# A change to a kernel

A Trainium2 kernel in raw Bass. Each change is traced through the code before it is run; then its result is given, and at the end why.

## The inputs

From the reference program:

~~~python
D_MODEL = 1024
BATCH = 1
SEQ = 512
DEPTH = 2
EPS = 1e-6
CHUNK = 64
HEAD_DIM = 128
HG_HEADS = D_MODEL // 2 // HEAD_DIM
HG_DK = HEAD_DIM
HG_DV = HEAD_DIM
HG_W = HG_HEADS * HG_DK
RET_HEADS = D_MODEL // 2 // HEAD_DIM
RET_DK = HEAD_DIM
RET_DV = HEAD_DIM
RET_W = RET_HEADS * RET_DK
EVEN_SPLITS = (HG_W, HG_W, HG_HEADS * HG_DV, HG_HEADS * HG_DV,
               RET_W, RET_W, RET_HEADS * RET_DV, RET_HEADS * RET_DV)
EVEN_MIX_W = HG_HEADS * HG_DV + RET_HEADS * RET_DV
GLA_HEADS = 4
GLA_K_W = D_MODEL // 2
GLA_V_W = D_MODEL
GLA_DK = GLA_K_W // GLA_HEADS
GLA_DV = GLA_V_W // GLA_HEADS
GLA_RANK = 16
GLA_GATE_NORM = 16.0
ODD_SPLITS = (GLA_K_W, GLA_K_W, GLA_V_W, GLA_V_W, GLA_RANK)
N_EXPERTS = 16
N_GROUPS = 4
EXPERTS_PER_GROUP = N_EXPERTS // N_GROUPS
TOP_K = 2
D_EXPERT = D_MODEL // 2
ROPE_BASE = 10000.0
N_EVEN = (DEPTH + 1) // 2
N_ODD = DEPTH // 2
kernel_name = "hybrid_hgrn2_retnet_gla_grouped_moe_adaln"
_drawn_inputs = setup_inputs
def setup_inputs(seed: int = 0) -> dict:
    key = jax.random.key(seed)
    ks = jax.random.split(key, 24)
    nrm = jax.random.normal
    D = D_MODEL
    return {
        "x": nrm(ks[0], (BATCH, SEQ, D), jnp.float32),
        "c": nrm(ks[1], (BATCH, D), jnp.float32),
        "w_ada": nrm(ks[2], (DEPTH, D, 6 * D), jnp.float32) * (0.5 * D ** -0.5),
        "b_ada": nrm(ks[3], (DEPTH, 6 * D), jnp.float32) * 0.02,
        "norm_mix_w": 1.0 + 0.05 * nrm(ks[4], (DEPTH, D), jnp.float32),
        "norm_ffn_w": 1.0 + 0.05 * nrm(ks[5], (DEPTH, D), jnp.float32),
        "w_in_even": nrm(ks[6], (N_EVEN, D, sum(EVEN_SPLITS)), jnp.float32) * D ** -0.5,
        "hg_lb_logits": 0.1 * nrm(ks[7], (DEPTH + 1, HG_W), jnp.float32),
        "hg_norm_w": 1.0 + 0.05 * nrm(ks[8], (N_EVEN, HG_HEADS * HG_DV), jnp.float32),
        "ret_norm_w": 1.0 + 0.05 * nrm(ks[9], (N_EVEN, RET_HEADS * RET_DV), jnp.float32),
        "w_out_even": nrm(ks[10], (N_EVEN, EVEN_MIX_W, D), jnp.float32) * EVEN_MIX_W ** -0.5,
        "w_in_odd": nrm(ks[11], (N_ODD, D, sum(ODD_SPLITS)), jnp.float32) * D ** -0.5,
        "w_gla_a2": nrm(ks[12], (N_ODD, GLA_RANK, GLA_K_W), jnp.float32) * GLA_RANK ** -0.5,
        "b_gla_a2": 0.02 * nrm(ks[13], (N_ODD, GLA_K_W), jnp.float32),
        "gla_norm_w": 1.0 + 0.05 * nrm(ks[14], (N_ODD, GLA_V_W), jnp.float32),
        "w_out_odd": nrm(ks[15], (N_ODD, GLA_V_W, D), jnp.float32) * GLA_V_W ** -0.5,
        "w_router": nrm(ks[16], (D, N_EXPERTS), jnp.float32) * D ** -0.5,
        "b_router": 0.01 * nrm(ks[17], (N_EXPERTS,), jnp.float32),
        "w_gate": nrm(ks[18], (DEPTH, N_EXPERTS, D, D_EXPERT), jnp.float32) * D ** -0.5,
        "w_up": nrm(ks[19], (DEPTH, N_EXPERTS, D, D_EXPERT), jnp.float32) * D ** -0.5,
        "w_down": nrm(ks[20], (DEPTH, N_EXPERTS, D_EXPERT, D), jnp.float32) * D_EXPERT ** -0.5,
        "final_norm_w": 1.0 + 0.05 * nrm(ks[21], (D,), jnp.float32),
    }
def setup_inputs(seed=0):
    import zlib
    import numpy as np
    out = dict(_drawn_inputs(seed))
    spreads = {}
    factors = {'hg_lb_logits': 25.04, 'b_gla_a2': 8.0, 'gla_norm_w': 2.93}
    for name, (base, spread) in spreads.items():
        noise = np.random.default_rng([zlib.crc32(name.encode()), seed]).standard_normal(out[name].shape)
        drawn = base * np.exp(spread * noise) if base else spread * noise
        out[name] = __import__('jax').numpy.asarray(drawn.astype(out[name].dtype))
    for name, factor in factors.items():
        out[name] = (out[name] * factor).astype(out[name].dtype)
    return out
~~~

## The kernel

This version passes the check below. Parts that the changes do not touch are left out, as marked.

~~~python
from contextlib import ExitStack
import numpy as np
import concourse.bass as bass
from concourse import mybir
F32 = mybir.dt.float32
U32 = mybir.dt.uint32
U8 = mybir.dt.uint8
ALU = mybir.AluOpType
ACT = mybir.ActivationFunctionType
AX = mybir.AxisListType.X
P = 128
D = 1024
S = 512
DEPTH = 2
EPS = 1e-6
NT = S // P
KD = D // P
CHUNK = 64
NCH = S // CHUNK
HEADS = 4
E = 16
GROUPS = 4
EPG = E // GROUPS
DE = D // 2
KE = DE // P
UNIT = 8 * 512
NADA = 6 * D // 512
MAXOVER = 8
NLIST = E + MAXOVER + 2
GLA_RANK = 16
BIG = 100.0
ROUND = 1.5 * 2.0 ** 23
CONST_WIDTHS = [("ident", 128), ("select", 24), ("eps", 1), ("ones", 128), ("tri", 128), ("scanmask", 512),
# ... lines 34 to 36 left out
CONST_AT = {}
NCONST = 0
# ... lines 39 to 41 left out
NFIRST = CONST_AT["eps"][1]
def gamma_powers():
    f32 = np.float32
    lg = np.log1p(-np.exp2(f32(-5.0) - np.arange(HEADS, dtype=f32))).astype(f32)
    return lg.astype(np.float64)
def constants():
    f32 = np.float32
    c = np.zeros((P, NCONST), f32)
    def put(name, v):
        a, b = CONST_AT[name]
        c[:, a:b] = v
# ... lines 53 to 79 left out
    return c, np.tile(m, (1, NT))
ADA_GROUPS = [4, 8, 12]
GATES = {"hg": 0, "rg": 4, "gg0": 0, "gg1": 4}
def core_slots(kinds):
    heads = [(k, h) for k in kinds for h in range(HEADS)]
    out = [[("prep", *heads[0])], [("A", *heads[0]), ("prep", *heads[1])], [("B", *heads[0])]]
    for i, h in enumerate(heads):
        nxt = heads[i + 1] if i + 1 < len(heads) else None
        out.append([("C", *h)] + ([("A", *nxt)] if nxt else []))
        out.append([("D", *h)] + ([("B", *nxt)] if nxt else []) + ([("prep", *heads[i + 2])] if i + 2 < len(heads) else []))
    return out
def needs(step):
    kind, what, h = step
    if kind == "prep":
        return {"ret": [("rq", h), ("rk", h)], "hg": [("hf", h), ("hq", h)], "gla": [("gq", h), ("gk", h)]}[what]
    if kind == "B":
        return [({"ret": "rv", "hg": "hi", "gla": "gv0" if h < 2 else "gv1"}[what], 3)]
    return []
def gate_head(name, g):
    return {"rg": ("D", "ret", g), "hg": ("D", "hg", g), "gg0": ("D", "gla", g // 2), "gg1": ("D", "gla", 2 + g // 2)}[name]
# ... lines 100 to 117 left out
        def pop():
            for step in core.pop(0):
                st.append(step)
                done.add(step)
# ... lines 122 to 164 left out
def number(phases):
    seen = {}
    out = []
    for st in phases:
        ph = []
        for step in st:
            kind = step[0]
            ph.append((step, seen.get(kind, 0)))
            seen[kind] = seen.get(kind, 0) + 1
        out.append(ph)
    return out
FILLS = {"ret": [[0, 1, 2]], "hg": [[0, 1, 2, 3, 4, 5, 6]], "gla": [[0, 1, 2, 3], [4, 5, 6]]}
def update_at(what, c):
    if what == "gla":
        return 4 + c % 4 // 2, c % 2 * 2 * P
    return 4 + c // 4, c % 4 * P
def fills_before(n):
    return sum(len(FILLS[("ret", "hg", "gla")[h // HEADS]]) for h in range(n))
def rot_index(name, g):
    return g + (HEADS if name == "rk" else 0)
W_COLS = {"hq": 0, "hf": 1, "hi": 2, "hg": 3, "rq": 4, "rk": 5, "rv": 6, "rg": 7,
          "gq": 0, "gk": 1, "gv0": 2, "gv1": 3, "gg0": 4, "gg1": 5}
def ring_units(phases):
    out = []
    for layer, st in enumerate(phases):
        units = []
        for step in st:
            u = ("ada", step[1]) if step[0] == "ada" else ("w", step[1]) if step[0] == "proj" else None
            if u and u not in units:
                units.append(u)
        out.append(units)
    return out
class Chain:
    def __init__(self, eng, sem):
        self.eng, self.sem, self.n = eng, sem, 0
    def add(self, ins):
        ins.then_inc(self.sem, 1)
        self.n += 1
    def wait(self):
        self.eng.wait_ge(self.sem, self.n)
    def link(self, ins):
        self.add(ins)
        self.wait()
def keep(eng, reg, value):
    eng.reg_mov(reg, value)
    return eng.snap(reg)
def trunk(nc, x, c, w_ada, b_ada, norm_mix_w, norm_ffn_w, w_in_even, hg_lb_logits, hg_norm_w, ret_norm_w,
# ... lines 212 to 216 left out
    with ExitStack() as ctx:
        def sb(name, shape, dt=F32):
            return ctx.enter_context(nc.sbuf_tensor(name, shape, dt))
        def sem(name):
            return ctx.enter_context(nc.semaphore(name))
        def dram(name, shape, dt=F32):
            return nc.dram_tensor(name, shape, dt, kind="Internal").ap()
        ring = sb("ring", [P, 6, UNIT])
        X = sb("X", [P, NT, D])
        HT = sb("HT", [P, KD, S])
        OT = sb("OT", [P, KD, S])
        XN_EVEN = OT[:, :, :].rearrange("p k s -> p (k s)").rearrange("p (t d) -> p t d", t=NT)
        MX = sb("MX", [P, 6 * 2048])
        SC = ring[:, 4:6, :].rearrange("p a b -> p (a b)")
        C = sb("C", [P, NCONST])
        CM = sb("CM", [P, S], U8)
        VC = sb("VC", [P, 168])
        MOD = sb("MOD", [P, 2 * 48])
        AM = sb("AM", [P, 4, KD])
        WR = sb("WR", [P, KD, E])
        BR = sb("BR", [P, E])
# ... lines 238 to 242 left out
        PS = ctx.enter_context(nc.psum_tensor("PS", [P, 8, 512], F32))
        def K(name):
            a, b = CONST_AT[name]
            return C[:, a:b]
# ... lines 247 to 251 left out
        def sc(n):
            at[0] += n
            assert at[0] <= 2 * UNIT
            return SC[:, at[0] - n:at[0]]
        EB = [sc(512), sc(512)]
        BB = sc(512)
        KTS = sc(512).rearrange("p (i n) -> p i n", i=NT)
        SM = sc(512)
        SQ = sc(1024).rearrange("p (a n) -> p a n", a=2)
        RR = sc(512)
        shared = at[0]
        KB = [sc(512), sc(512)]
        SMR = sc(512)
        STH = sc(1024).rearrange("p (c n) -> p c n", c=8)
        SW = sc(512)
        ACC = [sc(512), sc(512)]
        AR = SW
        at[0] = shared
        STG = sc(2048).rearrange("p (c n) -> p c n", c=8)
        KTG = sc(512).rearrange("p (i n) -> p i n", i=NT)
# ... lines 272 to 274 left out
        KTODD = {"hg": SQ[:, 1, :].rearrange("p (i n) -> p i n", i=NT), "gla": KTG}
        def mx(k, n=1):
            return MX[:, k * 512:(k + n) * 512]
        def four(k):
            return MX[:, k * 512:(k + 4) * 512].rearrange("p (h n) -> p h n", h=4)
        FH, QH, VH, QR, KR_, VR = four(0), four(4), four(8), four(12), four(16), four(20)
        QG, KG, LA = four(0), four(4), four(16)
        VG = MX[:, 8 * 512:16 * 512].rearrange("p (t n) -> p t n", t=NT)
        A2 = MX[0:GLA_RANK, 20 * 512:21 * 512]
        GA = MX[0:GLA_RANK, 21 * 512:22 * 512]
        WT = MX[:, 22 * 512:22 * 512 + KD * GLA_RANK].rearrange("p (k n) -> p k n", k=KD)
        GBM, DGM = mx(20, 2), mx(22, 2)
        GBE, DGE = mx(0, 2), mx(2, 2)
        JT = mx(4)
        LT = MX[0:E, 4 * 512:5 * 512]
        JUNK = mx(13, 2)
        FW = mx(22, 2)
        XN = [XN_EVEN, mx(5, 8).rearrange("p (t d) -> p t d", t=NT)]
        CZ = mx(20)[:, 0:7 * KD].rearrange("p (k n) -> p k n", k=KD)
        HOT = [mx(16).rearrange("p (i n) -> p i n", i=NT), mx(17).rearrange("p (i n) -> p i n", i=NT)]
        COUNT = mx(15)[:, 0:P]
        G = [mx(5, 2), mx(7, 2)]
        GT = [mx(9, 2).rearrange("p (k n) -> p k n", k=KD), mx(11, 2).rearrange("p (k n) -> p k n", k=KD)]
        SG = mx(13)
        AA = mx(14)
        AT = mx(15).rearrange("p (k n) -> p k n", k=KE)
        Y = [mx(16, 2), mx(18, 2)]
        YG = [[mx(5, 2), mx(7, 2)], [mx(9, 2), mx(11, 2)]]
        RT = MX[:, 20 * 512:24 * 512].rearrange("p (n i e) -> p n i e", n=32, i=NT)
        ZERO = mx(22, 2)
        CMF = mx(8)
# ... lines 306 to 381 left out
        gb_psum = sem("gb_psum")
        gb_ready = sem("gb_ready")
        logits_done = sem("logits_done")
        logits_shifted = sem("logits_shifted")
# ... lines 386 to 402 left out
        def unit_slot(layer, key):
            n = units[layer].index(key)
            return n % 4, 16 * (n // 4 + 1)
        def expert_rows(w, l, e, rows):
            flat = w.rearrange("l e r n -> (l e r) n")
            base = e * rows + l * E * rows
            return flat[bass.ds(base, rows), :].rearrange("(k p) n -> p k n", p=P)
        ADA_SRC = [w_ada[a // NADA, :, (a % NADA) * 512:(a % NADA) * 512 + 512].rearrange("(k p) n -> p k n", p=P)
                   for a in range(DEPTH * NADA)]
        def unit_source(layer, key):
            if key[0] == "ada":
                return ADA_SRC[key[1]]
            name = key[1]
            if name.startswith("wo"):
                w = (w_out_even if layer == 0 else w_out_odd)[0]
                col = int(name[2])
            else:
                w = (w_in_even if layer == 0 else w_in_odd)[0]
                col = W_COLS[name]
            return w[:, col * 512:col * 512 + 512].rearrange("(k p) n -> p k n", p=P)
        def hT_bank(i):
            return 4 if i % 2 == 0 else 2
        def used_after(layer, key):
            last = None
            for step, n in phases[layer]:
                if key[0] == "ada" and step == ("ada", key[1]):
                    last = (ada_acc, n + 1) if n >= ADA_GROUPS[0] else (ada_col, n + 1)
                if key[0] == "w" and step[0] == "proj" and step[1] == key[1]:
                    last = (proj_done, n + 1)
            return last
        LAST_CORE = [8, 12]
        EXPERT = [("gateA", w_gate, D, 0, 0), ("upA", w_up, D, 0, 1), ("downA", w_down, DE, 0, 2),
                  ("gateB", w_gate, D, 1, 3), ("upB", w_up, D, 1, 4), ("downB", w_down, DE, 1, 5)]
        @block.sync
        def _(sp):
            regs = [sp.alloc_register(f"sp_r{k}") for k in range(9)]
            last_pair = odd = None
            for l in range(DEPTH):
# ... lines 441 to 477 left out
                if l == 1:
                    sp.wait_ge(gb_ready, 3)
                    sp.dma_start(FW, final_norm_w.rearrange("(o n) -> o n", o=1).to_broadcast([P, D])).then_inc(fw_in, 16)
                def weights(i0, b):
                    expert = sp.value_load(ctrl[0:1, bass.ds(i0 * 2 + (4 + b), 1)], min_val=0, max_val=E - 1)
                    vals = [keep(sp, regs[3 * b], i0 * 2 + (b + 1)), keep(sp, regs[3 * b + 1], i0 * 4 + (2 * b + 2))]
                    for (name, w, rows, _, s), (done, v) in zip(
                            EXPERT[3 * b:3 * b + 3],
                            ((m[l]["gate_done"], vals[0]), (m[l]["up_done"], vals[1]), (m[l]["down_done"], vals[0]))):
                        src = expert_rows(w, l, expert, rows)
                        sp.wait_ge(done, v)
                        view = slot_down[s] if rows == DE else slot[s]
                        sp.dma_start(view, src).then_inc(m[l][name], 16)
# ... lines 491 to 511 left out
                def gather(b):
                    pool.indirect_dma_start(G[b], None, xn_dram[l],
                                            bass.IndirectOffsetOnAxis(ap=cur[:, b:b + 1], axis=0)
                                            ).then_inc(ml["rows_gatheredA" if b == 0 else "rows_gatheredB"], 16)
# ... lines 516 to 571 left out
        def _(act):
# ... lines 573 to 588 left out
            def row_norm(n, i):
                if n == 0:
                    act.wait_ge(x_in, 16)
                else:
                    act.wait_ge(x_tile, NT * (n - 1) + i + 1)
                me.link(a(JUNK, X[:, i, :], ACT.Square, accum_out=stat[:, 0, i:i + 1]))
                a(stat[:, 1, i:i + 1], stat[:, 0, i:i + 1], ACT.Sqrt, bias=K("eps"), scale=1.0 / D).then_inc(root_ready, 1)
            def to_hT(n, i):
                shift = (n // 2) * 48 + (n % 2) * 24
                if n % 2:
                    act.wait_ge(xn_ready, NT * n + i + 1)
                    act.dma_start(xn_dram[n // 2][i * P:(i + 1) * P, :], XN[1][:, i, :]).then_inc(xn_stored, 16)
                act.wait_ge(am_ready, n + 1)
                act.wait_ge(hT_psum, NT * n + i + 1)
                for k in range(4):
                    ins = a(HT[:, k, i * P:(i + 1) * P], PS[:, hT_bank(i), k * P:(k + 1) * P], ACT.Identity,
                            bias=MOD[:, shift + k:shift + k + 1], scale=AM[:, n, k:k + 1])
                ins.then_inc(hT_act, 1)
            def gate_rows(n):
                act.wait_ge(gb_psum, n + 1)
                GB = GBM if n % 2 == 0 else GBE
                for half in range(2):
                    ins = a(GB[:, half * 512:half * 512 + 512], PS[:, 4 + half, :], ACT.Copy)
                    if half == 0:
                        me.add(ins)
                ins.then_inc(gb_ready, 1)
            for l in range(DEPTH):
                for (kind, *arg), n in phases[l]:
# ... lines 617 to 660 left out
                    elif kind == "prep":
# ... lines 662 to 668 left out
                        F = FH if what == "hg" else LA
# ... lines 670 to 713 left out
                def rows_out(b, v):
                    act.wait_ge(ml["rowsT_done"], v)
                    for k in range(4):
                        ins = a(GT[b][:, k, :], PS[:, 0, k * P:(k + 1) * P], ACT.Identity,
                                bias=MOD[:, shift + k:shift + k + 1], scale=AM[:, n_, k:k + 1])
                    ins.then_inc(ml["gt_act"], 1)
                rows_out(0, 1)
                def one_list(i, b):
                    i2 = keep(act, regs[0], i * 2)
                    i4 = keep(act, regs[1], i * 4)
                    act.wait_ge(ml["gate_done"], i2 + (b + 1))
                    a(SG, PS[:, 2, :], ACT.Silu).then_inc(ml["silu_done"], 1)
                    rows_out(1 - b, i4 + (2 * b + 3))
                    for f in range(2):
                        act.wait_ge(ml["prodT_done"], i4 + (2 * b + f + 1))
                        a(AT[:, 2 * f:2 * f + 2, :],
                          PS[:, 5, f * 256:(f + 1) * 256].rearrange("p (k n) -> p k n", k=2),
                          ACT.Copy).then_inc(ml["prodT_copied"], 1)
# ... lines 732 to 747 left out
        def took(layer, name, g):
            n = next(k for step, k in phases[layer] if step == ("proj", name, g))
            return taken[n % 2], n // 2 + 1
        @block.vector
        def _(dve):
# ... lines 753 to 758 left out
            L = VC[:, 136:148].rearrange("p (r h) -> p r h", r=3)
# ... lines 760 to 772 left out
            def modulation_scale(n):
                base = (n // 2) * 48 + (n % 2) * 24
                w = VC[:, 96 + 16 * (n % 2) + KD * (n // 2):][:, 0:KD]
                stt(AM[:, n, :], MOD[:, base + KD:base + 2 * KD], 1.0, w, ALU.add, ALU.mult).then_inc(am_ready, 1)
            def to_hT(n, i):
                shift = (n // 2) * 48 + (n % 2) * 24
                dve.wait_ge(am_ready, n + 1)
                dve.wait_ge(hT_psum, NT * n + i + 1)
                for k in range(4, KD):
                    ins = ts(HT[:, k, i * P:(i + 1) * P], PS[:, hT_bank(i) + 1, (k - 4) * P:(k - 3) * P],
                             AM[:, n, k:k + 1], MOD[:, shift + k:shift + k + 1], ALU.mult, ALU.add)
                ins.then_inc(hT_dve, 1)
            def row_norm(n, i):
                dve.wait_ge(root_ready, NT * n + i + 1)
                me.link(v.reciprocal(stat[:, 3, i:i + 1], stat[:, 1, i:i + 1]))
                ts(XN[n % 2][:, i, :], X[:, i, :], stat[:, 3, i:i + 1], None, ALU.mult).then_inc(xn_ready, 1)
            def final_norm(i):
                dve.wait_ge(root_ready, NT * 4 + i + 1)
                me.link(v.reciprocal(stat[:, 3, i:i + 1], stat[:, 1, i:i + 1]))
                stt(XN[0][:, i, :], X[:, i, :], stat[:, 3, i:i + 1], FW, ALU.mult, ALU.mult).then_inc(fin_ready, 1)
            def gate_diagonals(n):
                gate = (n // 2) * 48 + (n % 2) * 24 + 16
                DG = DGM if n % 2 == 0 else DGE
                for j in range(KD):
                    ins = ts(DG[:, j * P:(j + 1) * P], ident, MOD[:, gate + j:gate + j + 1], None, ALU.mult)
                    if j < KD - 1:
                        me.add(ins)
                ins.then_inc(diag_ready, 1)
            def decays(F, K_, Q, h, b, qscale):
                me.link(v.tensor_tensor_scan(BB, K("scanmask"), F[:, h, :], 0.0, ALU.mult, ALU.add))
                B3 = BB.rearrange("p (c n) -> p c n", c=NCH)
                mid = B3[:, :, CHUNK // 2 - 1:CHUNK // 2]
                me.add(v.tensor_copy(smal[:, b, 0, :].unsqueeze(2), mid))
                me.link(v.tensor_copy(smal[:, b, 3, :].unsqueeze(2), B3[:, :, CHUNK - 1:CHUNK]))
                me.add(tt(smal[:, b, 2, :], smal[:, b, 3, :], smal[:, b, 0, :], ALU.subtract))
                tt(F[:, h, :].rearrange("p (c n) -> p c n", c=NCH), B3, mid.to_broadcast([P, NCH, CHUNK]),
                   ALU.subtract).then_inc(mid_ready, 1)
            def decayed(F, K_, Q, b, qscale):
                c3 = lambda t: t.rearrange("p (c n) -> p c n", c=NCH)
                me.add(stt(Q, Q, qscale, EB[b], ALU.mult, ALU.mult))
                me.link(tt(K_, K_, F, ALU.mult))
                me.add(tt(c3(EB[b]), c3(Q), smal[:, b, 1, :].unsqueeze(2).to_broadcast([P, NCH, CHUNK]), ALU.mult))
                tt(c3(F), c3(K_), smal[:, b, 2, :].unsqueeze(2).to_broadcast([P, NCH, CHUNK]),
                   ALU.mult).then_inc(qk_ready, 1)
                me.wait()
            gates_seen = 0
            for l in range(DEPTH):
# ... lines 820 to 825 left out
                for (kind, *arg), n in phases[l]:
# ... lines 827 to 872 left out
                    elif kind == "proj":
                        name, g = arg
                        bank = PS[:, n % 2, :]
                        if name in ("rq", "rk"):
                            Q = (QR if name == "rq" else KR_)[:, g, :]
# ... lines 878 to 894 left out
                        elif name in ("wo0", "wo1"):
                            u = int(name[2])
                            dve.wait_ge(proj_done, n + 1)
                            dve.wait_ge(gb_ready, 2 * l + 1)
                            if u == 1 and g:
                                dve.wait_ge(x_tile, 2 * NT * l + g)
# ... lines 901 to 910 left out
                    elif kind == "prep":
# ... lines 912 to 920 left out
                        elif what == "hg":
                            F = FH[:, h, :]
# ... lines 923 to 948 left out
                    elif kind == "B":
# ... lines 950 to 952 left out
                        ST = STG if what == "gla" else STH
# ... lines 954 to 957 left out
                            for j, c_ in enumerate(cs):
                                bank_, col = update_at(what, c_)
                                u_ = PS[:, bank_, col:col + width]
                                if c_ == 0:
                                    ins = v.tensor_copy(ST[:, 1, :], u_)
                                else:
                                    dec = float(gamma[h]) if what == "ret" else smal[:, b, 3, c_:c_ + 1]
                                    ins = stt(ST[:, c_ + 1, :], ST[:, c_, :], dec, u_, ALU.mult, ALU.add)
                                if j < len(cs) - 1:
                                    me.link(ins)
                            ins.then_inc(states_ready, 1)
                            dve.wait_ge(states_ready, fb + f + 1)
                    elif kind == "D":
                        what, h = arg
                        dve.wait_ge(o_rstd, n + 1)
                        nh = 2 if what == "gla" else 1
                        for d in range(nh):
                            k = {"ret": 4 + h, "hg": h, "gla": 2 * h + d}[what]
                            ins = tt(OT[:, k, :], PS[:, 6 + d, :], RR, ALU.mult)
                            if d < nh - 1:
                                me.add(ins)
                        ins.then_inc(o_stored, 1)
                        n_core = n + 1
                n_ = 2 * l + 1
                ml = m[l]
                t = lambda k: RT[:, k, :, :]
                bc = lambda s_: s_.unsqueeze(2).to_broadcast([P, NT, E])
                LG, PR, SEL, TMP, OH1, OH2, SLE, MM, RK = (t(k) for k in range(9))
                red = lambda o, i_, op: v.tensor_reduce(o, i_, AX, op)
                sm_ = lambda k: small[:, k, :]
                dve.wait_ge(logits_done, l + 1)
                dve.wait_ge(cols_in, 32)
                lg = PS[:, 3, 0:NT * E].rearrange("p (i e) -> p i e", i=NT)
                me.link(red(sm_(0), lg, ALU.max))
                tt(LG, lg, bc(sm_(0)), ALU.subtract).then_inc(logits_shifted, 1)
                dve.wait_ge(logits_exp, l + 1)
                me.link(red(sm_(0), LG, ALU.add))
                me.link(v.reciprocal(sm_(1), sm_(0)))
                me.link(tt(PR, LG, bc(sm_(1)), ALU.mult))
                me.link(tt(SEL, PR, BR[:, :].unsqueeze(1).to_broadcast([P, NT, E]), ALU.add))
                g16 = lambda ap: ap.rearrange("p i (g e) -> p (i g) e", g=GROUPS)
                GSC = RT[:, 9, 0, :]
                GEQ = RT[:, 9, 1, :]
                GPN = RT[:, 9, 2, :]
                gi = lambda ap: ap.rearrange("p (i g) -> p i g", i=NT)
                me.link(red(GSC, g16(SEL), ALU.max))
                me.link(red(sm_(2), gi(GSC), ALU.max))
                bg = lambda s_: s_.unsqueeze(2).to_broadcast([P, NT, GROUPS])
                me.link(tt(gi(GEQ), gi(GSC), bg(sm_(2)), ALU.is_ge))
                me.link(stt(gi(GEQ), gi(GEQ), -BIG, K("iota_g_big").unsqueeze(1).to_broadcast([P, NT, GROUPS]),
                            ALU.mult, ALU.add))
                me.link(red(sm_(3), gi(GEQ), ALU.min))
                me.link(tt(gi(GSC), gi(GEQ), bg(sm_(3)), ALU.is_equal))
                me.link(ts(GPN, GSC, -1.0, 1e30, ALU.add, ALU.mult))
                b16 = lambda ap: ap.unsqueeze(2).to_broadcast([P, NT * GROUPS, EPG])
                me.link(tt(g16(SEL), g16(SEL), b16(GSC), ALU.mult))
                me.link(tt(g16(SEL), g16(SEL), b16(GPN), ALU.add))
                def pick(OH, s_):
                    me.link(red(sm_(s_), SEL, ALU.max))
                    me.link(tt(TMP, SEL, bc(sm_(s_)), ALU.is_ge))
                    me.link(stt(TMP, TMP, -BIG, K("iota_e_big").unsqueeze(1).to_broadcast([P, NT, E]), ALU.mult, ALU.add))
                    me.link(red(sm_(s_), TMP, ALU.min))
                    me.link(tt(OH, TMP, bc(sm_(s_)), ALU.is_equal))
                pick(OH1, 4)
                me.link(stt(SEL, OH1, -3e38, SEL, ALU.mult, ALU.add))
                pick(OH2, 5)
                tt(MM, OH1, OH2, ALU.add).then_inc(picks_ready, 1)
                for OH, o_ in ((OH1, 6), (OH2, 7)):
                    me.link(tt(TMP, PR, OH, ALU.mult))
                    me.link(red(sm_(o_), TMP, ALU.add))
                me.link(tt(sm_(8), sm_(6), sm_(7), ALU.add))
                me.link(v.reciprocal(sm_(9), sm_(8)))
                me.add(tt(sm_(6), sm_(6), sm_(9), ALU.mult))
                me.add(tt(sm_(7), sm_(7), sm_(9), ALU.mult))
                me.link(v.tensor_tensor_scan(COUNT, ones, ones, 0.0, ALU.mult, ALU.add))
                dve.wait_ge(ranks_done, l + 1)
                me.add(v.tensor_copy(rowt[:, 0, :], PS[:, 3, NT * E:NT * E + E]))
                me.link(v.tensor_copy(RK, PS[:, 3, 0:NT * E].rearrange("p (i e) -> p i e", i=NT)))
                me.link(stt(TMP, RK, 1.0, MM, ALU.add, ALU.mult))
                for e in range(2):
                    ins = tt(HOT[e], TMP[:, :, e:e + 1].to_broadcast([P, NT, P]),
                             COUNT.unsqueeze(1).to_broadcast([P, NT, P]), ALU.is_equal)
                    if e == 0:
                        me.add(ins)
                ins.then_inc(hot_ready, 1)
                me.link(ts(rowt[:, 1, :], rowt[:, 0, :], float(P), None, ALU.is_gt))
                me.link(stt(rowt[:, 1, :], rowt[:, 0, :], float(2 * P), rowt[:, 1, :], ALU.is_gt, ALU.add))
                me.link(stt(rowt[:, 1, :], rowt[:, 0, :], float(3 * P), rowt[:, 1, :], ALU.is_gt, ALU.add))
                me.link(v.tensor_tensor_scan(rowt[:, 2, :], ones[:, 0:E], rowt[:, 1, :], 0.0, ALU.mult, ALU.add))
                me.link(v.memset(ctrlf[:, :], 0.0))
                me.link(v.tensor_copy(ctrlf[:, 2:2 + E], K("iota_e")))
                cmp8 = RT[:, 10:12, :, :].rearrange("p a i e -> p (a i) e")
                me.link(tt(cmp8, rowt[:, 2:3, :].to_broadcast([P, MAXOVER, E]),
                           K("iota_j").unsqueeze(2).to_broadcast([P, MAXOVER, E]), ALU.is_le))
                over = ctrlf[:, 2 + E:2 + E + MAXOVER]
                me.link(red(over, cmp8, ALU.add))
                me.link(ts(over, over, float(E - 1), None, ALU.min))
                total = rowt[:, 2, E - 1:E]
                for k in range(2, MAXOVER, 2):
                    me.link(stt(ctrlf[:, 0:1], total, float(k), ctrlf[:, 0:1], ALU.is_ge, ALU.add))
                me.link(stt(ctrlf[:, 1:2], ctrlf[:, 0:1], -2.0, total, ALU.mult, ALU.add))
                me.link(ts(ctrlf[:, 0:1], ctrlf[:, 0:1], float(E // 2 - 1), None, ALU.add))
                v.tensor_copy(ctrl[:, :], ctrlf[:, :]).then_inc(ctrl_ready, 1)
                dve.wait_ge(first_ids, l + 1)
                v.tensor_copy(cur[:, :], PS[:, 2, 0:2]).then_inc(first_rows, 1)
                me.link(tt(rowt[:, 3, :], rowt[:, 2, :], rowt[:, 1, :], ALU.subtract))
                me.link(tt(rowt[:, 3, :], rowt[:, 3, :], K("iota_e"), ALU.subtract))
                me.link(ts(rowt[:, 3, :], rowt[:, 3, :], float(E - 1), float(P), ALU.add, ALU.mult))
                me.link(ts(TMP, RK, float(P), None, ALU.is_ge))
                me.link(tt(TMP, TMP, rowt[:, 3:4, :].to_broadcast([P, NT, E]), ALU.mult))
                me.link(tt(SLE, TMP, RK, ALU.add))
                me.link(stt(SLE, K("iota_e").unsqueeze(1).to_broadcast([P, NT, E]), float(P), SLE, ALU.mult, ALU.add))
                for OH, k in ((OH1, 0), (OH2, 1)):
                    me.link(tt(TMP, SLE, OH, ALU.mult))
                    me.link(red(sm_(10 + k), TMP, ALU.add))
                both = small[:, 10:12, :]
                nlist = small[:, 2:4, :]
                me.link(ts(nlist, both, 0.5 - P / 2, 1.0 / P, ALU.add, ALU.mult))
                me.link(ts(nlist, nlist, ROUND, None, ALU.add))
                me.link(ts(nlist, nlist, -ROUND, None, ALU.add))
                me.link(ts(nlist, nlist, float(1 - P * NLIST), None, ALU.mult))
                me.add(v.tensor_copy(slots[:, :, :], both))
                stt(places[:, :, :], both, float(NLIST), nlist, ALU.mult, ALU.add).then_inc(slots_ready, 1)
                dve.wait_ge(ctrl_ready, l + 1)
                pairs = dve.value_load(ctrl[0:1, 0:1], min_val=E // 2 - 1, max_val=(E + MAXOVER) // 2 - 1) + 1
                odd = dve.value_load(ctrl[0:1, 1:2], min_val=0, max_val=1)
                odd_reg = dve.alloc_register(f"dve_odd{l}")
                dve.reg_mov(odd_reg, odd)
                regs = [dve.alloc_register(f"dve{l}_r{k}") for k in range(4)]
                shift = l * 48 + 24
                def rows_out(b, val):
                    dve.wait_ge(ml["rowsT_done"], val)
                    for k in range(4, KD):
                        ins = ts(GT[b][:, k, :], PS[:, 1, (k - 4) * P:(k - 3) * P], AM[:, n_, k:k + 1],
                                 MOD[:, shift + k:shift + k + 1], ALU.mult, ALU.add)
                    ins.then_inc(ml["gt_dve"], 1)
                rows_out(0, 2)
                dve.wait_ge(gb_ready, n_ + 1)
                v.memset(start[:, :], 0.0).then_inc(ml["y_ready"], 2)
                def one_list(i, b):
                    i2 = keep(dve, regs[0], i * 2)
                    i4 = keep(dve, regs[1], i * 4)
                    i16 = keep(dve, regs[2], i * 16 + 16)
                    rows_out(1 - b, i4 + (2 * b + 4))
                    for f in range(2):
                        dve.wait_ge(ml["silu_done"], i2 + (b + 1))
                        dve.wait_ge(ml["up_done"], i4 + (2 * b + f + 1))
                        tt(AA[:, f * 256:(f + 1) * 256], SG[:, f * 256:(f + 1) * 256], PS[:, 3 + f, 0:256],
                           ALU.mult).then_inc(ml["prod_done"], 1)
                    dve.wait_ge(ml["down_done"], i2 + (b + 1))
                    dve.wait_ge(ml["y_storedA" if b == 0 else "y_storedB"], i16)
                    for h_ in range(2):
                        tt(Y[b][:, h_ * 512:h_ * 512 + 512], PS[:, 6 + h_, :], GBE[:, h_ * 512:h_ * 512 + 512],
                           ALU.mult).then_inc(ml["y_ready"], 1)
                with dve.Fori(0, pairs) as i:
                    for b in range(2):
                        one_list(i, b)
                with dve.If_ne(odd_reg, 0):
                    one_list(pairs, 0)
                if l == 0:
                    modulation_scale(n_ + 1)
                else:
                    dve.wait_ge(fw_in, 16)
                for i in range(NT):
                    for k in range(2):
                        q = 2 * (i % 2) + k
                        dve.wait_ge(yg_in[q], 16 * (2 * l + i // 2 + 1))
                        ins = stt(X[:, i, :], YG[i % 2][k], sm_(6 + k)[:, i:i + 1], X[:, i, :], ALU.mult, ALU.add)
                        if k == 0:
                            me.link(ins)
                        else:
                            ins.then_inc(x_tile, 1)
                    if i:
                        if l == 1:
                            final_norm(i - 1)
                        else:
                            row_norm(n_ + 1, i - 1)
                            if i >= 2:
                                to_hT(n_ + 1, i - 2)
                if l == 0:
                    row_norm(n_ + 1, NT - 1)
                    to_hT(n_ + 1, NT - 2)
                    to_hT(n_ + 1, NT - 1)
                else:
                    final_norm(NT - 1)
        @block.tensor
        def _(pe):
            mm = nc.tensor.matmul
            pe.wait_ge(firsts_in, 16)
            pe.wait_ge(rows_in, 16 * 9)
            nc.tensor.transpose(PS[:, 0, 0:128], rows1, ident)
            nc.tensor.transpose(PS[:, 0, 128:168], rows2[0:40, :], ident[0:40, 0:40]).then_inc(rowsT, 1)
            pe.wait_ge(rows_copied, 1)
            def to_hT(n, i):
                pe.wait_ge(xn_ready, NT * n + i + 1)
                if i >= 2:
                    pe.wait_ge(hT_act, NT * n + i - 1)
                    pe.wait_ge(hT_dve, NT * n + i - 1)
                elif n % 2:
                    if i == 0:
                        pe.wait_ge(gb_ready, n)
                    else:
                        pe.wait_ge(o_rstd, LAST_CORE[n // 2])
                        pe.wait_ge(keys_copied, LAST_CORE[n // 2])
                for k in range(KD):
                    ins = nc.tensor.transpose(PS[:, hT_bank(i) + k // 4, (k % 4) * P:(k % 4 + 1) * P],
                                              XN[n % 2][:, i, k * P:(k + 1) * P], ident)
                ins.then_inc(hT_psum, 1)
            def hT_complete(n, i):
                pe.wait_ge(hT_act, NT * n + i + 1)
                pe.wait_ge(hT_dve, NT * n + i + 1)
            def gate_rows(n):
                pe.wait_ge(diag_ready, n + 1)
                if n % 2:
                    pe.wait_ge(gb_ready, n)
                pe.wait_ge(states_ready, fills_before(LAST_CORE[n // 2]))
                DG = DGM if n % 2 == 0 else DGE
                for half in range(2):
                    ins = mm(PS[:, 4 + half, :], ones, DG[:, half * 512:half * 512 + 512], start=True, stop=True)
                ins.then_inc(gb_psum, 1)
            sums, scores = 0, 0
            for l in range(DEPTH):
                for (kind, *arg), n in phases[l]:
                    if kind == "ht":
                        to_hT(*arg)
                        if tuple(arg) == (0, NT - 1):
                            hT_complete(*arg)
                    elif kind == "logits":
                        n_, i = arg
                        hT_complete(n_, i)
                        pe.wait_ge(cols_in, 32)
                        for k in range(KD):
                            ins = mm(PS[0:E, 6, i * P:(i + 1) * P], WR[:, k, :], HT[:, k, i * P:(i + 1) * P],
                                     start=k == 0, stop=k == KD - 1)
                        if i == NT - 1:
                            ins.then_inc(logitsT_done, 1)
                    elif kind == "adacol":
                        a_ = arg[0]
                        g_ = next(g for g in range(3) if a_ < sum(ADA_GROUPS[:g + 1]))
                        r, count = a_ - sum(ADA_GROUPS[:g_]), ADA_GROUPS[g_]
                        if g_:
                            pe.wait_ge(ada_stored, g_)
                        if g_ == 0:
                            pe.wait_ge(cz_ready, 1)
                            s, val = unit_slot(l, ("ada", a_))
                            pe.wait_ge(unit_in[l][s], val)
                            for k in range(KD // 2):
                                mm(PS[0:count, 7, :], CZ[:, k, 3 - r:3 - r + count], slot[s][:, k, :],
                                   start=r == 0 and k == 0, stop=False, skip_group_check=True)
                        pe.wait_ge(ada_acc, a_ + 1)
                        mm(PS[0:count, 7, :], K("select")[:, 12 - r:12 - r + count], ACC[a_ % 2],
                           start=r == 0 and g_ > 0, stop=r == count - 1, skip_group_check=True).then_inc(ada_col, 1)
                    elif kind == "adaT":
                        g_ = arg[0]
                        count = ADA_GROUPS[g_]
                        pe.wait_ge(ada_copied, g_ + 1)
                        for j in range(4):
                            ins = nc.tensor.transpose(PS[:, 7, 16 * j:16 * j + count], AR[0:count, j * P:(j + 1) * P],
                                                      ident[0:count, 0:count])
                        ins.then_inc(ada_T, 1)
                    elif kind == "low":
                        pe.wait_ge(tail_in, 32)
                        for k in range(KD):
                            ins = mm(PS[0:GLA_RANK, 7, :], WT[:, k, :], HT[:, k, :], start=k == 0, stop=k == KD - 1)
                        ins.then_inc(low_done, 1)
                    elif kind == "lowz":
                        h = arg[0]
                        pe.wait_ge(low_copied, 1)
                        if h >= 2:
                            pe.wait_ge(low_biased, h - 1)
                        mm(PS[:, 4 + h % 2, :], A2[:, h * P:(h + 1) * P], GA, start=True, stop=True).then_inc(low_z, 1)
                    elif kind == "proj":
                        name, g = arg
                        bank = PS[:, n % 2, :]
                        s, val = unit_slot(l, ("w", name))
                        if g == 0:
                            pe.wait_ge(unit_in[l][s], val)
                        if n >= 2:
                            pe.wait_ge(taken[n % 2], n // 2)
                        if name == "wo0" and g == 0:
                            for name_ in (("rg", "hg") if l == 0 else ("gg0", "gg1")):
                                for g_ in (2, 3):
                                    pe.wait_ge(*took(l, name_, g_))
                        for k in range(KD):
                            if name[0:2] == "wo":
                                lhs, rhs = OT[:, k, g * P:(g + 1) * P], slot[s][:, k, :]
                            elif name in ("rv", "hi", "gv0", "gv1"):
                                lhs, rhs = HT[:, k, g * P:(g + 1) * P], slot[s][:, k, :]
                            else:
                                lhs, rhs = slot[s][:, k, g * P:(g + 1) * P], HT[:, k, :]
                            ins = mm(bank, lhs, rhs, start=k == 0, stop=k == KD - 1)
                        ins.then_inc(proj_done, 1)
                    elif kind == "A":
                        what, h = arg
                        Qs = {"ret": QR, "hg": QH, "gla": QG}[what][:, h, :]
                        Ks = {"ret": KR_[:, h, :], "hg": KB[n % 2], "gla": KG[:, h, :]}[what]
                        Kd = {"ret": KR_, "hg": FH, "gla": LA}[what][:, h, :]
                        pe.wait_ge(qk_ready, n + 1)
                        scores += 1
                        if sums:
                            pe.wait_ge(o_rstd, sums)
                        if n:
                            pe.wait_ge(masked, n)
                            pe.wait_ge(keys_copied, n)
                        for i in range(NT):
                            sl = slice(i * P, (i + 1) * P)
                            ins = mm(PS[:, 2, sl], Ks[:, sl], Qs[:, sl], start=True, stop=True)
                        ins.then_inc(scores_done, 1)
                        for i in range(NT):
                            sl = slice(i * P, (i + 1) * P)
                            ins = nc.tensor.transpose(PS[:, 3, sl], Kd[:, sl], ident)
                        ins.then_inc(keysT_done, 1)
                    elif kind == "B":
                        what, h = arg
                        pe.wait_ge(keys_copied, n + 1)
                        for g in (2, 3):
                            pe.wait_ge(*took(l, needs(("B", what, h))[0][0], g))
                        fb = fills_before(n)
                        if n:
                            pe.wait_ge(states_ready, fb)
                        V = {"ret": VR, "hg": VH, "gla": VG}[what]
                        width = 256 if what == "gla" else 128
                        for f, cs in enumerate(FILLS[what]):
                            if f:
                                pe.wait_ge(states_ready, fb + f)
                            for j, c_ in enumerate(cs):
                                if what == "ret":
                                    keys, i = KTS, c_
                                else:
                                    keys, i = (KTODD[what] if c_ % 2 else KTS), c_ // 2
                                bank_, col = update_at(what, c_)
                                ins = mm(PS[:, bank_, col:col + width], keys[:, i, :],
                                         V[:, i, h * width:(h + 1) * width], start=True, stop=True)
                            ins.then_inc(u_done, 1)
                    elif kind == "C":
                        what, h = arg
                        pe.wait_ge(masked, n + 1)
                        pe.wait_ge(states_ready, fills_before(n + 1))
                        if n:
                            pe.wait_ge(o_stored, n)
                        if what == "gla" and h == 0:
                            pe.wait_ge(low_copied, 1)
                        V = {"ret": VR, "hg": VH, "gla": VG}[what]
                        mask = SMR if what == "ret" else SM
                        ST = STG if what == "gla" else STH
                        width = 256 if what == "gla" else 128
                        step_ = P if what == "ret" else CHUNK
                        for d in range(width // P):
                            o_ = PS[:, 6 + d, :]
                            for i in range(NT):
                                sl = slice(i * P, (i + 1) * P)
                                mm(o_[:, sl], V[:, i, h * width + d * P:h * width + (d + 1) * P], mask[:, sl],
                                   start=i == 0, stop=False, skip_group_check=True)
                            for c_ in range(1, S // step_):
                                sl = slice(c_ * step_, (c_ + 1) * step_)
                                ins = mm(o_[:, sl], ST[:, c_, d * P:(d + 1) * P], EB[n % 2][:, sl], start=False,
                                         stop=c_ == S // step_ - 1, skip_group_check=True)
                        ins.then_inc(o_done, 1)
                    elif kind == "D":
                        what, h = arg
                        nh = 2 if what == "gla" else 1
                        sums += 1
                        pe.wait_ge(masked, scores)
                        sq = sum(2 if k >= 2 * HEADS else 1 for k in range(n + 1))
                        pe.wait_ge(o_squared, sq)
                        for d in range(nh):
                            ins = mm(PS[:, 2, :], ones, SQ[:, d, :], start=d == 0, stop=d == nh - 1)
                        ins.then_inc(o_sum, 1)
                    elif kind == "gb":
                        gate_rows(arg[0])
                n_ = 2 * l + 1
                ml = m[l]
                pe.wait_ge(logitsT_copied, l + 1)
                for i in range(NT):
                    ins = nc.tensor.transpose(PS[:, 3, i * E:(i + 1) * E], LT[:, i * P:(i + 1) * P], ident[0:E, 0:E])
                ins.then_inc(logits_done, 1)
                pe.wait_ge(picks_ready, l + 1)
                MM = RT[:, 7, :, :]
                mm(PS[:, 3, 0:NT * E].rearrange("p (i e) -> p i e", i=NT), K("tri"), MM, start=True, stop=False,
                   skip_group_check=True)
                for j in range(NT):
                    rest = NT - j
                    ins = mm(PS[:, 3, (j + 1) * E:(NT + 1) * E].rearrange("p (i e) -> p i e", i=rest), ones,
                             RT[:, 7, j:j + 1, :].to_broadcast([P, rest, E]), start=False, stop=j == NT - 1,
                             skip_group_check=True)
                ins.then_inc(ranks_done, 1)
                pe.wait_ge(hot_ready, l + 1)
                for e in range(2):
                    for i in range(NT):
                        ins = mm(PS[:, 2, e:e + 1], HOT[e][:, i, :], K("tokid")[:, i:i + 1], start=i == 0, stop=i == NT - 1)
                ins.then_inc(first_ids, 1)
                pe.wait_ge(ctrl_ready, l + 1)
                pairs = pe.value_load(ctrl[0:1, 0:1], min_val=E // 2 - 1, max_val=(E + MAXOVER) // 2 - 1) + 1
                odd = pe.value_load(ctrl[0:1, 1:2], min_val=0, max_val=1)
                odd_reg = pe.alloc_register(f"pe_odd{l}")
                pe.reg_mov(odd_reg, odd)
                regs = [pe.alloc_register(f"pe{l}_r{k}") for k in range(4)]
                def rows_in_T(b):
                    for k in range(KD):
                        ins = nc.tensor.transpose(PS[:, k // 4, (k % 4) * P:(k % 4 + 1) * P],
                                                  G[b][:, k * P:(k + 1) * P], ident)
                        if k % 4 == 3:
                            ins.then_inc(ml["rowsT_done"], 1)
                pe.wait_ge(ml["rows_gatheredA"], 16)
                rows_in_T(0)
                pe.wait_ge(slots_ready, l + 1)
                pe.wait_ge(first_rows, l + 1)
                pe.wait_ge(gb_ready, n_ + 1)
                def one_list(i, b):
                    i1 = keep(pe, regs[0], i * 16 + 16)
                    i2 = keep(pe, regs[1], i * 2)
                    i4 = keep(pe, regs[2], i * 4)
                    gate, up, down = slot[3 * b], slot[3 * b + 1], slot_down[3 * b + 2]
                    ab = "AB"[b]
                    pe.wait_ge(ml["gate" + ab], i1)
# ... lines 1373 to 1383 left out
                    def products_T(f):
                        for q in (2 * f, 2 * f + 1):
                            ins = nc.tensor.transpose(PS[:, 5, q * P:(q + 1) * P], AA[:, q * P:(q + 1) * P], ident)
                        ins.then_inc(ml["prodT_done"], 1)
# ... lines 1388 to 1417 left out
_INS = ["x", "c", "w_ada", "b_ada", "norm_mix_w", "norm_ffn_w", "w_in_even", "hg_lb_logits", "hg_norm_w",
        "ret_norm_w", "w_out_even", "w_in_odd", "w_gla_a2", "b_gla_a2", "gla_norm_w", "w_out_odd", "w_router",
        "b_router", "w_gate", "w_up", "w_down", "final_norm_w"]
def kernel(**inputs):
# ... lines 1422 to 1426 left out
    for name, a in [(n, inputs[n]) for n in _INS] + [("consts", table), ("cmask", mask)]:
        a = np.ascontiguousarray(a)
        arrays[f"in_{name}"] = a
        args.append(nc.dram_tensor(f"in_{name}", a.shape, mybir.dt.from_np(a.dtype), kind="ExternalInput").ap())
    args.append(nc.dram_tensor("out_0", (1, S, D), F32, kind="ExternalOutput").ap())
# ... lines 1432 to 1435 left out
~~~

## The check

Each version is built for the chip and then run in the instruction-level simulator with its race detector on. The run must end, and the outputs must be finite and agree with the reference within bounds. A version can fail by a data race, a semaphore race, a deadlock, NaN or inf, wrong values, a read of memory that it has not written, or a refusal by the build. The simulator fills memory that was never written with NaN and refuses most reads of bytes that still belong to an earlier tile. The race detector takes semaphore waits and drains, with what follows from them, as order. Queue order serves between TensorE's matmuls and transposes, except in the row-tile case below; on another engine it does not order a compute instruction's write after an earlier compute instruction's read, whatever the distance. It also counts as data races, when nothing orders them, two engines on one PSUM bank and 32-partition quadrant, reads included; two matmuls from different row tiles of one tiling mode into one bank and quadrant; and two Pool instructions in which different Q7 cores both read or both write the same 16 partitions, the cores being counted from each operand's start partition. A wait on an engine's compute instruction covers its earlier compute instructions. Most reads of SBUF or PSUM bytes last written under another tensor's name are refused, padding included.

## Change 1, to the kernel above

~~~diff
--- before.py
+++ after.py
@@ -1169,7 +1169,7 @@
             def gate_rows(n):
                 pe.wait_ge(diag_ready, n + 1)
                 if n % 2:
-                    pe.wait_ge(gb_ready, n)
+                    pe.wait_ge(gb_ready, n + 1)
                 pe.wait_ge(states_ready, fills_before(LAST_CORE[n // 2]))
                 DG = DGM if n % 2 == 0 else DGE
                 for half in range(2):
~~~

### Trace

1. The diff has one hunk, in the tensor engine's `gate_rows(n)`. For odd `n`, `pe.wait_ge(gb_ready, n)` becomes `pe.wait_ge(gb_ready, n + 1)`. It touches the semaphore `gb_ready` and, behind it, `diag_ready`, `gb_psum`, PSUM banks 4 and 5, and the buffers `DGM`, `DGE`, `GBM`, `GBE`. No shape or index moves.

2. Who increments `gb_ready`? The printed increment is in the scalar engine's `gate_rows(n)`: it begins with `act.wait_ge(gb_psum, n + 1)`, copies `PS[:, 4 + half, :]` into `GB` for two halves, and ends with `ins.then_inc(gb_ready, 1)`. The `if half == 0: me.add(ins)` sends the first copy's increment to the chain's semaphore. So each call adds exactly one to `gb_ready`, and call `n` does so after `gb_psum` has reached `n + 1`.

3. Who increments `gb_psum`? The tensor engine's `gate_rows(n)`, on its last matmul: `ins.then_inc(gb_psum, 1)`, after the waits. One per call.

4. Values call by call. The other users give the numbering: `dve.wait_ge(gb_ready, 2 * l + 1)` at `wo0`/`wo1` needs the mixer gate (n = 0 for layer 0, n = 2 for layer 1), and `dve.wait_ge(gb_ready, n_ + 1)` with `n_ = 2 * l + 1` needs the expert gate (n = 1, 3). `sp.wait_ge(gb_ready, 3)` before loading `FW` over `mx(22, 2)`, which is `DGM`, agrees with call n = 2 having finished. Four calls give final counts of 4 for each semaphore.

5. First trip, n = 0: `n % 2` is 0, the changed line is skipped. The matmuls run, `gb_psum` = 1, the scalar engine copies, `gb_ready` = 1.

6. Second trip, n = 1: `pe.wait_ge(diag_ready, 2)`, then the changed line asks for `gb_ready` >= 2. At this point `gb_ready` is 1. The second increment comes from the scalar call n = 1, which first waits for `gb_psum` >= 2. The second `gb_psum` increment is on the matmul that stands after the changed wait in the same tensor queue. Before the change the wait asked for 1, which the scalar call n = 0 supplies, protecting banks 4 and 5 from being rewritten while that call reads them.

7. Could another increment of `gb_ready` fill the gap? The name is created by `gb_ready = sem("gb_ready")`. All other printed uses are waits: `sp` (3), `dve` (2 * l + 1 and `n_ + 1`), `pe` in `to_hT` (`gb_ready, n`) and in `one_list`'s preamble (`gb_ready, n_ + 1`). If an unseen line added one more, the existing thresholds would run one ahead of the copies they stand for: `gb_ready` 2 would be met before `GBE` is written, and the vector engine's `Y` product reads `GBE` after that wait. The thresholds fit exactly one increment per scalar call.

8. Is the n = 1 call reached at all? `schedule` is partly left out, but `elif kind == "gb": gate_rows(arg[0])` is the route, and layer 0's list section waits `pe.wait_ge(gb_ready, n_ + 1)` = 2 on the same tensor queue. So some call must deliver the second copy before the lists, and only n = 1 can, since the scalar call n = 1 writes `GBE`. The tensor call n = 1 must therefore stand in the stream.

9. Could the two calls run in another order, with n = 1 first? Then `wait_ge(gb_ready, 2)` would stand with at most fewer increments behind it, so it blocks equally. The odd call also waits `diag_ready` >= 2, after both sets of diagonals. No order helps, since the awaited increment depends on a later instruction of the waiting queue; the Trainium skill describes each engine as its own instruction stream with its own program counter, synchronised only through semaphores, so the tensor stream does not go past the wait.

10. Middle effect: the scalar queue stalls in its n = 1 call on `gb_psum` >= 2, the vector engine later at `gb_ready` >= 2, and the sync engine at 3. Trip n = 3 would ask 4 against 3 in the same way, but is never reached.

11. Would something else fail earlier? The changed wait only lengthens an order; work before it is that of the passing version, so no race, bad read or value appears ahead of the stall. The shape rules for the build are untouched, and the wait value is a plain integer.

12. Weighing: the cycle tensor wait → `gb_ready` 2 → scalar copy → `gb_psum` 2 → tensor matmul after the wait closes on every schedule at n = 1. The forecast is that the run stops without ending, a deadlock.

Verdict before the run: it deadlocks (chance of passing: 2 in 100).

### Result

The version deadlocked.

~~~text
DeadlockException: Deadlock detected!
simulate(): machine quiescent with 11 timeline(s) still parked — deadlock:
  Core 0: ACT waits for PE, PE waits for ACT.
  The program has branches, so an instruction said to be still to come may never run.
  Core 0: ACT is stuck at I-1395 (Activation, kernel.py:611): gb_psum (Sem171) is 1 and must be >= 2. PE I-4587 (Matmult, kernel.py:1176) would add 1, but comes 2 instructions after I-4585, where PE is stuck; 2 more instructions would add to it.
  Core 0: PE is stuck at I-4585 (EventSemaphore, just before kernel.py:1176): gb_ready (Sem172) is 1 and must be >= 2. ACT I-1396 (Activation, kernel.py:611) would add 1, but comes 1 instruction after I-1395, where ACT is stuck; 2 more instructions would add to it.
  Core 0: DVE is stuck at I-2671 (EventSemaphore, just before kernel.py:903): proj_done (Sem143) is 33 and must be >= 34. PE I-4596 (Matmult, kernel.py:1248) would add 1, but comes 10 instructions after I-4585, where PE is stuck; 38 more instructions would add to it.
  Core 0: SP is stuck at I-114 (DMACopy, kernel.py:463): proj_done (Sem143) is 33 and must be >= 36. PE I-4596 (Matmult, kernel.py:1248) would add 1, 
~~~

## Trying a fix

Step 6 found this fault: the tensor queue holds at `gb_ready` 1, wanting 2, ahead of its own `gb_psum` increment, which the scalar copy needs. The bank guard needs `n`; the change's stronger wait for `n + 1` must follow the matmuls. The same slip stands nowhere else.

~~~diff
--- before.py
+++ after.py
@@ -1170,5 +1170,5 @@
                 pe.wait_ge(diag_ready, n + 1)
                 if n % 2:
-                    pe.wait_ge(gb_ready, n + 1)
+                    pe.wait_ge(gb_ready, n)
                 pe.wait_ge(states_ready, fills_before(LAST_CORE[n // 2]))
                 DG = DGM if n % 2 == 0 else DGE
@@ -1176,4 +1176,6 @@
                     ins = mm(PS[:, 4 + half, :], ones, DG[:, half * 512:half * 512 + 512], start=True, stop=True)
                 ins.then_inc(gb_psum, 1)
+                if n % 2:
+                    pe.wait_ge(gb_ready, n + 1)
             sums, scores = 0, 0
             for l in range(DEPTH):
~~~

Before the matmuls the wait asks for 1 or 3, which the preceding scalar call supplies; after `gb_psum` rises, the wait for 2 or 4 can be met. The message shows the scalar engine already parked at that copy, so nothing earlier holds it for n = 1. The remaining risk is layer 1, n = 3, where a left-out scalar step might need later tensor work; the shared phase order makes that unlikely. No counts change. Chance of passing: 95 in 100.

The patched version passed the check.

The run confirms that the program ends and agrees with the reference, layer 1's n = 3 included, which the try's guess at left-out scalar steps had left open; it was not run on a chip. The first hunk restores the original line and so cures the deadlock; alone it gives back the starting kernel, which passes the check. The second adds more order than needed, since the starting kernel passes without it; it holds later tensor work until the scalar copies are done. The second hunk was not tested alone.

## Why change 1 failed

The rule comes from the code's order of waits and increments: a queue cannot wait for an increment that depends on a later instruction of its own. Before the change, threshold `n` asked only that the previous gate's copies out of banks 4 and 5 were done, and those rest on matmuls already issued. A chip would hang too (not run): the Trainium skill's page "Debugging Trainium Hangs" lists an unsatisfiable set of semaphore waits as a cause.

The trace in hindsight. Step 6 decided it, and it holds.

Step 10 is false in "the vector engine later at `gb_ready` >= 2, and the sync engine at 3". The message has DVE stuck on `proj_done`, 33 against 34, and SP on `proj_done`, 33 against 36, so neither was held at the `gb_ready` wait that the step names for it. The scalar part of that step is right.

Step 8 rested on the partly unseen `schedule`; I-4585 shows that call n = 1 is reached. Step 7's doubt about an unseen increment is settled by `gb_ready` standing at 1. Step 4's four calls agree with one blocked `gb_psum` increment and two more to come.

To carry over. When a semaphore threshold is raised, find the instructions that can supply the extra increments and follow what they wait for; if the count cannot be reached without an instruction behind the raised wait on the same queue, the wait can never be met.
